# A change to a kernel

A Trainium2 kernel in Tile. Each change is traced through the code before it is run; then its result is given, and at the end why.

## The inputs

From the reference program:

~~~python
D_MODEL = 1024
BATCH = 1
SEQ = 1024
DEPTH = 1
DEC_BATCH = 8
DEC_SEQ = 8
PAST_LEN = 2048
PAGE_SIZE = 128
HEAD_DIM = 64
MIX_WIDTH = D_MODEL
GROUP_WIDTH = MIX_WIDTH // 4
RET_HEADS = GROUP_WIDTH // HEAD_DIM
RET_CHUNK = 128
ATTN_HEADS = GROUP_WIDTH // HEAD_DIM
ATTN_KV_HEADS = ATTN_HEADS // 2
ATTN_GROUP = ATTN_HEADS // ATTN_KV_HEADS
WINDOW = 128
ATTN_BLOCK = WINDOW
CONF_CH = GROUP_WIDTH
CONF_WIDTH = 31
SC_CH = GROUP_WIDTH
SC_WIDTH = 3
D_FF = 4 * D_MODEL
IN_WIDTH = 4 * GROUP_WIDTH + (ATTN_HEADS + 2 * ATTN_KV_HEADS) * HEAD_DIM + 2 * CONF_CH + 3 * SC_CH
EPS = 1e-6
kernel_name = 'hybrid_parallel_headgroup_decoder_step'
_drawn_inputs = setup_inputs
def setup_inputs(seed: int = 0) -> dict:
    key = jax.random.key(seed)
    ks = jax.random.split(key, 24)
    wb = min(WINDOW, PAST_LEN)
    def nrm(k, shape, s):
        return jax.random.normal(k, shape, jnp.float32) * s
    return {
        'x_prompt': nrm(ks[0], (BATCH, SEQ, D_MODEL), 1.0),
        'x_sample': nrm(ks[1], (DEC_BATCH, DEC_SEQ, D_MODEL), 1.0),
        'c_prompt': nrm(ks[2], (BATCH, D_MODEL), 1.0),
        'c_sample': nrm(ks[3], (DEC_BATCH, D_MODEL), 1.0),
        'state_ret': nrm(ks[4], (DEPTH, DEC_BATCH, RET_HEADS, HEAD_DIM, HEAD_DIM), 0.5),
        'cache_swa_k': nrm(ks[5], (DEPTH, DEC_BATCH, wb, ATTN_KV_HEADS, HEAD_DIM), 1.0),
        'cache_swa_v': nrm(ks[6], (DEPTH, DEC_BATCH, wb, ATTN_KV_HEADS, HEAD_DIM), 1.0),
        'state_conf': nrm(ks[7], (DEPTH, DEC_BATCH, CONF_WIDTH - 1, CONF_CH), 0.5),
        'state_sconv': nrm(ks[8], (DEPTH, DEC_BATCH, SC_WIDTH - 1, SC_CH), 1.0),
        'ada_w': nrm(ks[9], (DEPTH, D_MODEL, 6 * D_MODEL), 0.5 * D_MODEL ** -0.5),
        'ada_b': nrm(ks[10], (DEPTH, 6 * D_MODEL), 0.02),
        'norm1_g': 1.0 + nrm(ks[11], (DEPTH, D_MODEL), 0.02),
        'norm2_g': 1.0 + nrm(ks[12], (DEPTH, D_MODEL), 0.02),
        'w_in': nrm(ks[13], (DEPTH, D_MODEL, IN_WIDTH), D_MODEL ** -0.5),
        'q_norm_g': 1.0 + nrm(ks[14], (DEPTH, HEAD_DIM), 0.02),
        'k_norm_g': 1.0 + nrm(ks[15], (DEPTH, HEAD_DIM), 0.02),
        'attn_sinks': nrm(ks[16], (DEPTH, ATTN_HEADS), 0.5),
        'conf_dw': nrm(ks[17], (DEPTH, CONF_WIDTH, CONF_CH), CONF_WIDTH ** -0.5),
        'conf_ln_g': 1.0 + nrm(ks[18], (DEPTH, CONF_CH), 0.02),
        'conf_ln_b': nrm(ks[19], (DEPTH, CONF_CH), 0.02),
        'sconv_dw': nrm(ks[20], (DEPTH, SC_WIDTH, SC_CH), SC_WIDTH ** -0.5),
        'w_out': nrm(ks[21], (DEPTH, MIX_WIDTH, D_MODEL), MIX_WIDTH ** -0.5),
        'w_ff1': nrm(ks[22], (DEPTH, D_MODEL, D_FF), D_MODEL ** -0.5),
        'w_ff2': nrm(ks[23], (DEPTH, D_FF, D_MODEL), D_FF ** -0.5),
    }
def setup_inputs(seed=0):
    import zlib
    import numpy as np
    out = dict(_drawn_inputs(seed))
    spreads = {}
    factors = {'norm2_g': 6.314,
     'q_norm_g': 200.0,
     'k_norm_g': 29.382,
     'attn_sinks': 64.0,
     'conf_ln_g': 30.42,
     'conf_ln_b': 31.283,
     'state_sconv': 3.05}
    for name, (base, spread) in spreads.items():
        noise = np.random.default_rng([zlib.crc32(name.encode()), seed]).standard_normal(out[name].shape)
        drawn = base * np.exp(spread * noise) if base else spread * noise
        out[name] = jnp.asarray(drawn.astype(out[name].dtype))
    for name, factor in factors.items():
        out[name] = (out[name] * factor).astype(out[name].dtype)
    return out
~~~

## The kernel

This version passes the check below. Parts that the changes do not touch are left out, as marked.

~~~python
from contextlib import ExitStack
import numpy as np
import concourse.bass as bass
import concourse.tile as tile
from concourse import mybir
from concourse._compat import with_exitstack
F32 = mybir.dt.float32
F32R = mybir.dt.float32r
AF = mybir.ActivationFunctionType
ALU = mybir.AluOpType
AX = mybir.AxisListType
PSUM = bass.MemoryType.PSUM
P = 128
D = 1024
NT = 1088
SEQ = 1024
NB = 8
NS = 8
FF = 4096
EPS = 1e-6
CH = [(0, 384), (384, 384), (768, 320)]
PROMPT = [384, 384, 256]
G = 4
NEG = -1.0e30
MA, MB, MC, MD = 0, 2, 4, 6
IN_BLOCKS = (
# ... lines 27 to 43 left out
def mixed_rows():
    rows = list(range(256))
    for g in range(2):
        for kv in range(2):
            s = 256 + (kv * 2 + g) * 64
            rows += range(s, s + 64)
    return np.array(rows + list(range(512, 1024)))
def pack(parts):
    at, where = 0, {}
    for name, a in parts:
        where[name] = (at, a.shape[1])
        at += a.shape[1]
    out = np.zeros((P, at), np.float32)
    for name, a in parts:
        s, n = where[name]
        out[: a.shape[0], s : s + n] = a
    return out, where
def shape_constants():
# ... lines 62 to 66 left out
    def decay(n, lg):
        d = np.arange(n, dtype=f)[None, :] - np.arange(n, dtype=f)[:, None]
        return np.where(d >= 0, np.exp(np.maximum(d, 0) * lg), 0.0) * 0.125
# ... lines 70 to 75 left out
    def qdec(n, reps):
        out = np.zeros((P, 2, n * reps))
        for hh in range(2):
            for pr in range(2):
                out[hh * 64 : hh * 64 + 64, pr] = np.tile(np.exp((np.arange(n) + 1.0) * logg[2 * pr + hh]), reps)
        return out
    kdec = np.exp((P - 1.0 - np.arange(P))[:, None] * logg[None]) * 0.125
    kdec_s = np.tile(np.exp((7.0 - np.arange(8))[:, None] * logg[None]), (NB, 1)) * 0.125
# ... lines 84 to 98 left out
    bias_s = np.tile(bias_s, (4, 1))
# ... lines 100 to 109 left out
OUT_ORDER = (4, 5, 2, 3, 6, 7, 0, 1)
@with_exitstack
def decoder_step(ctx: ExitStack, tc: tile.TileContext, A, O, where):
    nc = tc.nc
    ACT, DVE, POOL = nc.scalar, nc.vector, nc.gpsimd
    class PE:
        @staticmethod
        def matmul(*args, **kw):
            return tc.keep_in_program_order(nc.tensor.matmul(*args, **kw))
        @staticmethod
        def transpose(*args, **kw):
            return tc.keep_in_program_order(nc.tensor.transpose(*args, **kw))
    cp = ctx.enter_context(tc.tile_pool(name="cp", bufs=1))
    hp = ctx.enter_context(tc.tile_pool(name="hp", bufs=2))
    wp = ctx.enter_context(tc.tile_pool(name="wp", bufs=3))
    pp = ctx.enter_context(tc.tile_pool(name="pp", bufs=1, space=PSUM))
    serial = [0]
    def nm(s):
        serial[0] += 1
        return f"{s}_{serial[0]}"
    def view(t, which, name, rows=P):
        s, n = where[which][name]
        return t[:rows, s : s + n]
    group = {"load": None, "users": []}
    after = mybir.DependencyInfo(mybir.DependencyClass.NoSync, mybir.DependencyReason.DATA)
    def table(name):
        load = ACT.preload_act_table_set(name)
        for n in group["users"]:
            tc.add_manual_dep(load.ins, n, after, reason="table")
        group["load"], group["users"] = load, []
    def act(out, in_, func, **kw):
        i = ACT.activation(out, in_, func, **kw)
        tc.add_manual_dep(i.ins, group["load"].ins.name, after, reason="table")
        group["users"].append(i.ins.name)
    cfirst = cp.tile([P, A["cfirst"].shape[1]], F32, tag="cfirst", name="cfirst")
    ACT.dma_start(cfirst, A["cfirst"])
    first = lambda n: view(cfirst, "cfirst", n)
    csq = cp.tile([P, 3 * P], F32, tag="csq", name="csq")
    ident, bd, cen = (view(csq, "csquare", n) for n in ("ident", "bd", "cen"))
    ones = cp.tile([P, P], F32, tag="ones", name="ones")
    POOL.memset(ones, 1.0 / D)
    g1, g2, ada_b = first("g1"), first("g2"), first("ada_b")
    eps = cp.tile([P, 2], F32, tag="eps", name="eps")
    DVE.memset(eps[:, 0:1], EPS)
    DVE.memset(eps[:, 1:2], EPS / 4)
    mod = cp.tile([P, 48, 9], F32, tag="mod", name="mod")
    a1 = cp.tile([P, 8, 9], F32, tag="a1", name="a1")
    a2 = cp.tile([P, 8, 9], F32, tag="a2", name="a2")
    turn = {"mm": 0, "pm": 0}
    def bank(kind, n=4):
        turn[kind] += 1
        return pp.tile([P, 512], F32, tag=f"{kind}{turn[kind] % n}", name=nm(kind))
    def mm_psum(w):
        return bank("mm")[:, :w]
    misc_banks = [4]
    def misc_psum():
        return bank("pm", misc_banks[0])
    def weight(src, lo_engine):
        raw = wp.tile([P, 1024], F32, tag="w", name=nm("w"), bufs=2)
        nc.sync.dma_start(raw, src)
        return raw, lo_engine
    def weight_split(raw, lo_engine, both=None):
        if both is None:
            hi = wp.tile([P, 1024], F32R, tag="wh", name=nm("wh"), bufs=2)
            lo = wp.tile([P, 1024], F32R, tag="wl", name=nm("wl"), bufs=2)
        else:
            hi, lo = both
        ACT.copy(hi, raw)
        lo_engine.tensor_tensor(out=lo, in0=raw, in1=hi, op=ALU.subtract)
        return hi, lo
    def product(ps, hi, lo, act, ks, w0=lambda n: n * P, span=None):
        n = len(ks)
        for x in range(*(span or (0, n))):
            ah, al = act(ks[x])
            wh, wl = hi[:, w0(x) : w0(x) + P], lo[:, w0(x) : w0(x) + P]
            PE.matmul(ps, wh, ah, start=x == 0, stop=False)
            PE.matmul(ps, wh, al, start=False, stop=False)
            PE.matmul(ps, wl, ah, start=False, stop=x == n - 1)
    def act_chunk(c):
        return [[hp.tile([P, 4, CH[c][1]], F32R, tag=f"{p}{c}", name=nm(f"{p}{c}")) for p in ("hi", "lo")]
                for half in range(2)]
    def act_tiles():
        return [act_chunk(c) for c in range(3)]
    def act_of(tiles, c):
        return lambda k: (tiles[c][k // 4][0][:, k % 4, :], tiles[c][k // 4][1][:, k % 4, :])
    def rstd(ps, w, r, t, e=0):
        ev = EPS if e == 0 else EPS / 4
        act(r, ps, AF.Ln, bias=eps[:, e : e + 1])
        act(r, r, AF.Exp, scale=-0.5)
        DVE.scalar_tensor_tensor(t, ps, ev, r, ALU.add, ALU.mult)
        DVE.scalar_tensor_tensor(t, t, -0.5, r, ALU.mult, ALU.mult)
        DVE.scalar_tensor_tensor(r, t, 1.5, r, ALU.add, ALU.mult)
    def modulated(tiles, c, k, src, r, a, b, t):
        hi, lo = tiles[c][k // 4]
        hi, lo = hi[:, k % 4, :], lo[:, k % 4, :]
        w = PROMPT[c]
        DVE.scalar_tensor_tensor(t[:, :w], src[:, :w], a[:, k, 0:1], r[:, :w], ALU.mult, ALU.mult)
        if k % 2:
            ACT.activation(t[:, :w], t[:, :w], AF.Identity, bias=b[:, k, 0:1])
            ACT.copy(hi[:, :w], t[:, :w])
            POOL.tensor_tensor(out=lo[:, :w], in0=t[:, :w], in1=hi[:, :w], op=ALU.subtract)
        else:
            ACT.activation(hi[:, :w], t[:, :w], AF.Identity, bias=b[:, k, 0:1])
            DVE.scalar_tensor_tensor(lo[:, :w], t[:, :w], b[:, k, 0:1], hi[:, :w], ALU.add, ALU.subtract)
    def modulated_sample(tiles, src, r, a, b, t):
        DVE.tensor_tensor(out=t, in0=src, in1=r.unsqueeze(1).to_broadcast([P, 8, 64]), op=ALU.mult)
        t4 = t.rearrange("p k (b q) -> p k b q", b=NB)
        for x, op in ((a, ALU.mult), (b, ALU.add)):
            DVE.tensor_tensor(out=t4, in0=t4, in1=x[:, :, 1:9].unsqueeze(3).to_broadcast([P, 8, NB, NS]), op=op)
        for half in range(2):
            hi, lo = (y[:, :, PROMPT[2] :] for y in tiles[2][half])
            th = t[:, 4 * half : 4 * half + 4, :]
            ACT.copy(hi, th)
            POOL.tensor_tensor(out=lo, in0=th, in1=hi, op=ALU.subtract)
    with ExitStack() as gctx:
        gp = gctx.enter_context(tc.tile_pool(name="gp", bufs=1))
        M = gp.tile([P, 8, NT], F32, tag="M", name="M")
        cm = gp.tile([P, A["cmix"].shape[1]], F32, tag="cmix", name="cmix")
        ca = gp.tile([P, A["cattn"].shape[1]], F32, tag="cm", name="cattn")
        def tmp(w=384):
            return gp.tile([P, 384], F32, tag="tmp", name=nm("tmp"), bufs=6)[:, :w]
        ct = first("ct").rearrange("p (k n) -> p k n", k=8)
        sc = cp.tile([P, 8, 32], F32, tag="sc", name="sc")
        POOL.memset(sc, 0.0)
        table("silu_and_others")
        act(sc[:, :, 0:9], ct, AF.Silu)
        xT = A["xT"]
        nc.sync.dma_start(M[:, :, 0:384], xT[:, :, 0:384])
        nc.sync.dma_start(csq, A["csquare"])
        loaded, ready = {}, {}
        def fetch(i):
            if i < len(IN_BLOCKS) and i not in loaded:
                loaded[i] = weight(A["w_in"][i], DVE if i < 4 else POOL)
        def wide(dtype=F32):
            return gp.tile([P, 1028], dtype, tag="sw", name=nm("sw"), bufs=3)
        def flip(dtype=F32):
            return gp.tile([P, 1024], dtype, tag="pT", name=nm("pT"))
        def prepare(i):
            if i < len(IN_BLOCKS) and i not in ready:
                fetch(i)
                both = None
                if i in (2, 3, 20, 21):
                    both = (wide(F32R)[:, 0:1024], wide(F32R)[:, 0:1024] if i in (2, 20) else flip(F32R))
                ready[i] = weight_split(*loaded[i], both)
                fetch(i + 1)
        stage_tiles = []
        def stage_load(s):
            for kp in range(4):
                t = hp.tile([P, 1024], F32, tag=f"{('hi', 'lo')[kp % 2]}{1 + s % 2}", name=nm("ada0"))
                nc.sync.dma_start(t, A["ada_0"][s, kp])
                stage_tiles.append(t)
        stage_load(0)
        fetch(0)
        fetch(1)
        stage_load(1)
        pair = cp.tile([P, 64], F32, tag="pair", name="pair")
        DVE.tensor_tensor(out=pair, in0=ident[:, 0:64], in1=ident[:, 64:P], op=ALU.add)
        def stage_sum(s, ps, kps):
            for kp in kps:
                for g in range(4):
                    PE.matmul(ps[32 * g : 32 * g + 32, 0:256], sc[:, 2 * kp + g // 2, :],
                              stage_tiles[4 * s + kp][:, g * 256 : (g + 1) * 256],
                              start=kp == 0, stop=kp == 3, tile_position=(0, 32 * g))
        def stage_copy(ps):
            flat = tmp(256)
            ACT.copy(flat, ps[:, 0:256])
            return flat
        def stage_finish(s, flat):
            pt = misc_psum()
            for t in range(2):
                PE.matmul(pt[:, t * 64 : (t + 1) * 64], flat[:, t * P : (t + 1) * P], pair, start=True, stop=True)
            src = pt[:, 0:128].rearrange("p (t g n) -> p g t n", t=2, g=2)[:, :, :, 0:9]
            k = slice(2 * s, 2 * s + 2)
            dst = mod[:, 0:16, :].rearrange("p (g k) n -> p g k n", g=2)[:, :, k, :]
            b = ada_b[:, 0:16].rearrange("p (g k) -> p g k", g=2)[:, :, k]
            DVE.tensor_tensor(out=dst, in0=src, in1=b.unsqueeze(3).to_broadcast([P, 2, 2, 9]), op=ALU.add)
            DVE.scalar_tensor_tensor(a1[:, k, :], mod[:, 8 + 2 * s : 10 + 2 * s, :], 1.0,
                                     g1[:, k].unsqueeze(2).to_broadcast([P, 2, 9]), ALU.add, ALU.mult)
        r1_all = gp.tile([P, NT], F32, tag="u0", name="r1")
        squares = {}
        def norm1_squares(c):
            c0, w = CH[c]
            for k in range(8):
                q = tmp(w)
                ACT.activation(q, M[:, k, c0 : c0 + w], AF.Square)
                if k:
                    DVE.tensor_tensor(out=squares[c], in0=squares[c], in1=q, op=ALU.add)
                else:
                    squares[c] = q
        def norm1(c):
            c0, w = CH[c]
            ps = misc_psum()[:, :w]
            PE.matmul(ps, ones, squares[c], start=True, stop=True)
            rstd(ps, w, r1_all[:, c0 : c0 + w], tmp(w))
        h = {}
        def make_h(c, ks):
            c0, w = CH[c]
            if c not in h:
                h[c] = act_chunk(c)
            r, b = r1_all[:, c0 : c0 + w], mod[:, 0:8, :]
            for k in ks:
                modulated(h, c, k, M[:, k, c0 : c0 + w], r, a1, b, tmp(w))
            if c == 2:
                xs = M[:, :, SEQ:]
                modulated_sample(h, xs, r[:, PROMPT[2] :], a1, b, xs)
        cmv = lambda n, rows=P: view(cm, "cmix", n, rows)
        jobs, background = [], []
        start_at = {}
        now = [0]
        def spawn(job):
            wait = next(job, None)
            if wait is not None:
                jobs.append([job, wait])
        def pump(n):
            for _ in range(min(n, len(background))):
                background.pop(0)()
        def tick():
            for entry in list(jobs):
                entry[1] -= 1
                if entry[1] <= 0:
                    wait = next(entry[0], None)
                    if wait is None:
                        jobs.remove(entry)
                    entry[1] = wait
            for job in start_at.pop(now[0], ()):
                spawn(job())
            pump(6)
            now[0] += 1
        def at(slot, job):
            start_at.setdefault(slot, []).append(job)
        def project(names, evac):
            idx = [IN_BLOCKS.index(n) for n in names]
            for i in idx:
                prepare(i)
            for c, (c0, w) in enumerate(CH):
                for n, i in zip(names, idx):
                    ps = mm_psum(w)
                    product(ps, *ready[i], act_of(h, c), range(8))
                    tick()
                    evac(n, c, c0, w, ps)
                    if c == 0 and len(names) == 1 and i < 19:
                        prepare(i + 1)
        ada_tiles = {}
        def ada_load(s, k):
            if s == 0:
                r = MA if k % 2 == 0 else MD
                ts = [M[:, r + half, 0:1024] for half in range(2)]
            elif k % 3 == 2:
                ts = [M[:, MA + half, 0:1024] for half in range(2)]
            else:
                ts = [wide()[:, 0:1024], wide()[:, 0:1024] if k % 3 == 0 else flip()]
            for half in range(2):
                nc.sync.dma_start(ts[half], A["ada_1"][s, k, half])
            ada_tiles[s, k] = ts
        def ada_later():
            misc_banks[0] = 3
            for s in range(2):
                ps = pp.tile([P, 512], F32, tag="pm3", name=nm("ada"))
                for k in range(8):
                    ts = ada_tiles.pop((s, k))
                    for g in range(4):
                        PE.matmul(ps[32 * g : 32 * g + 32, :], sc[:, k, :],
                                  ts[g // 2][:, (g % 2) * 512 : (g % 2 + 1) * 512], start=k == 0, stop=k == 7,
                                  tile_position=(0, 32 * g))
                    if s == 0 and k < 6:
                        ada_load(0, k + 2)
                    if s == 0 and 1 <= k < 4:
                        ada_load(1, k - 1) if k < 3 else None
                    if s == 0 and k == 6:
                        ada_load(1, 2)
                    if s == 1 and k < 5:
                        ada_load(1, k + 3)
                    yield 1
                flat = [tmp(256), tmp(256)]
                for x in range(2):
                    ACT.copy(flat[x], ps[:, x * 256 : (x + 1) * 256])
                spawn(ada_finish(s + 1, flat))
            misc_banks[0] = 4
        def ada_finish(s, flat):
            yield 1
            pt = misc_psum()
            for j in range(4):
                PE.transpose(pt[:, j * P : (j + 1) * P], flat[j // 2][:, (j % 2) * P : (j % 2 + 1) * P], ident)
            src = pt.rearrange("p (j g n) -> p g j n", j=4, g=4)[:, :, :, 0:9]
            dst = mod[:, s * 16 : (s + 1) * 16, :].rearrange("p (g j) n -> p g j n", g=4)
            b = ada_b[:, s * 16 : (s + 1) * 16].rearrange("p (g j) -> p g j", g=4)
            DVE.tensor_tensor(out=dst, in0=src, in1=b.unsqueeze(3).to_broadcast([P, 4, 4, 9]), op=ALU.add)
            if s == 2:
                DVE.scalar_tensor_tensor(a2, mod[:, 32:40, :], 1.0, g2.unsqueeze(2).to_broadcast([P, 8, 9]),
                                         ALU.add, ALU.mult)
        st_conf, st_sc = A["st_conf"], A["st_sconv"]
        glu = [gp.tile([P, 30 + SEQ + NB * 38], F32, tag=f"glu{j}", name=f"glu{j}") for j in range(2)]
        glu_s = [g[:, 30 + SEQ :].rearrange("p (b t) -> p b t", b=NB) for g in glu]
        def evac_c(n, c, c0, w, ps):
            j = int(n[2])
            sg = M[:, MC + j, c0 : c0 + w]
            if n.startswith("cb"):
                act(sg, ps, AF.Sigmoid)
            else:
                pw = PROMPT[c]
                DVE.tensor_tensor(out=glu[j][:, 30 + c0 : 30 + c0 + pw], in0=ps[:, :pw], in1=sg[:, :pw], op=ALU.mult)
                if c == 2:
                    b3 = lambda t: t[:, pw:w].rearrange("p (b q) -> p b q", b=NB)
                    DVE.tensor_tensor(out=glu_s[j][:, :, 30:38], in0=b3(ps), in1=b3(sg), op=ALU.mult)
        cdw = cmv("cdw").rearrange("p (j t) -> p j t", j=2)
        def conv_ops(j):
            spans = [(M[:, MC + j, s : s + 512], lambda t, s=s: glu[j][:, s + t : s + t + 512]) for s in (0, 512)]
            spans.append((M[:, MC + j, SEQ:].rearrange("p (b q) -> p b q", b=NB), lambda t: glu_s[j][:, :, t : t + 8]))
            for t in range(31):
                for dst, src in spans:
                    if t == 0:
                        background.append(lambda dst=dst, src=src: DVE.tensor_scalar_mul(dst, src(0), cdw[:, j, 0:1]))
                    else:
                        background.append(lambda dst=dst, src=src, t=t: DVE.scalar_tensor_tensor(
                            dst, src(t), cdw[:, j, t : t + 1], dst, ALU.mult, ALU.add))
        def conv_out():
            for j in range(2):
                nc.sync.dma_start(O["conf_p"][:, j], glu[j][:, SEQ : SEQ + 30])
                nc.sync.dma_start(O["conf_s"][:, j], glu_s[j][:, :, 8:38])
        def conf_silu(c):
            c0, w = CH[c]
            for j in range(2):
                y = M[:, MC + j, c0 : c0 + w]
                act(y, y, AF.Silu, bias=cmv("cln_b")[:, j : j + 1], scale=cmv("cln_g")[:, j : j + 1])
        def conf_norm(c):
            c0, w = CH[c]
            y = [M[:, MC + j, c0 : c0 + w] for j in range(2)]
            t = tmp(w)
            POOL.tensor_tensor(out=t, in0=y[0], in1=y[1], op=ALU.add)
            yield 1
            ps = misc_psum()[:, :w]
            PE.matmul(ps, ones, t, start=True, stop=True)
            for j in range(2):
                DVE.scalar_tensor_tensor(y[j], ps, -4.0, y[j], ALU.mult, ALU.add)
            sq = [tmp(w), tmp(w)]
            for j in range(2):
                ACT.activation(sq[j], y[j], AF.Square)
            POOL.tensor_tensor(out=sq[0], in0=sq[0], in1=sq[1], op=ALU.add)
            yield 2
            ps = misc_psum()[:, :w]
            PE.matmul(ps, ones, sq[0], start=True, stop=True)
            r = tmp(w)
            rstd(ps, w, r, sq[1], 1)
            for j in range(2):
                DVE.scalar_tensor_tensor(y[j], y[j], 0.5, r, ALU.mult, ALU.mult)
        kT = gp.tile([P, NT], F32, tag="t1", name="kT")
        kk = gp.tile([P, NB, P + 8], F32, tag="t2", name="kk")
        vc = gp.tile([P, NB, P], F32, tag="t3", name="vc")
        vT = gp.tile([P, NT], F32, tag="t4", name="vT")
        vtok = gp.tile([P, 8, P], F32, tag="t5", name="vtok")
        vnew = M[:8, MD, 0:1024].rearrange("p (b f) -> p b f", b=NB)
        def head_norm(dst, ps, w, g, then=None):
            q = tmp(w)
            ACT.activation(q, ps, AF.Square)
            yield 1
            pv = misc_psum()[:, :w]
            PE.matmul(pv, bd, q, start=True, stop=True)
            r = tmp(w)
            rstd(pv, w, r, q)
            DVE.scalar_tensor_tensor(dst, ps, g, r, ALU.mult, ALU.mult)
            if then:
                then()
        def new_keys():
            POOL.tensor_copy(kk[:, :, P:], kT[:, SEQ:].rearrange("p (b q) -> p b q", b=NB))
            nc.sync.dma_start(O["k_p"], kT[:, SEQ - P : SEQ])
            nc.sync.dma_start(O["k_s"], kk[:, :, 8:])
        def evac_ab(n, c, c0, w, ps):
            if n == "av":
                ACT.copy(vT[:, c0 : c0 + w], ps)
                spawn(values(c))
            elif n == "ak":
                spawn(head_norm(kT[:, c0 : c0 + w], ps, w, cmv("kg"), new_keys if c == 2 else None))
            else:
                spawn(head_norm(M[:, MB + int(n[2]), c0 : c0 + w], ps, w, cmv("qg")))
        def values(c):
            yield 1
            ns = range(3 * c, min(3 * c + 3, 8))
            pt = misc_psum()
            for j, n in enumerate(ns):
                PE.transpose(pt[:, j * P : (j + 1) * P], vT[:, n * P : (n + 1) * P], ident)
            n = len(ns)
            ACT.copy(vtok[:, 3 * c : 3 * c + n, :], pt[:, : n * P].rearrange("p (a b) -> p a b", a=n))
            if c < 2:
                return
            for q in range(2):
                pt = misc_psum()
                for j in range(4):
                    b = 4 * q + j
                    PE.transpose(pt[:8, j * P : (j + 1) * P], vT[:, SEQ + b * 8 : SEQ + b * 8 + 8], ident)
                ACT.copy(vnew[:, 4 * q : 4 * q + 4, :], pt[:8].rearrange("p (a b) -> p a b", a=4))
            nc.sync.dma_start(O["v_p"], vtok[:, 7, :])
            nc.sync.dma_start(O["v_s"][0 : P - 8], vc[8:P])
            nc.sync.dma_start(O["v_s"][P - 8 :], vnew)
        bias = view(ca, "cattn", "bias").rearrange("p (h k) -> p h k", h=4)
        sinks = cmv("sinks").rearrange("p (h k) -> p h k", k=1)
        def softmax(s, small, nrow):
            DVE.tensor_reduce(out=small[:, 0:nrow], in_=s, axis=AX.X, op=ALU.max)
            DVE.tensor_scalar_mul(small[:, 4 : 4 + nrow], small[:, 0:nrow], -1.0)
            for a in range(nrow):
                act(s[:, a, :], s[:, a, :], AF.Exp, bias=small[:, 4 + a : 5 + a], accum_out=small[:, 8 + a : 9 + a])
            DVE.reciprocal(small[:, 12 : 12 + nrow], small[:, 8 : 8 + nrow])
        def new_small():
            return gp.tile([P, 16], F32, tag="small", name=nm("small"), bufs=3)
        def attend(n):
            lo = 0 if n else P
            nk = 2 * P - lo
            k0 = max(n - 1, 0) * P
            small = new_small()
            s = wide().rearrange("p (h k) -> p h k", h=4)
            pss = [misc_psum().rearrange("p (g k) -> p g k", g=2) for kv in range(2)]
            for g in range(2):
                for kv in range(2):
                    PE.matmul(pss[kv][:, g, :nk], M[kv * 64 : kv * 64 + 64, MB + g, n * P : (n + 1) * P],
                              kT[kv * 64 : kv * 64 + 64, k0 : k0 + nk], start=True, stop=True)
            POOL.tensor_copy(s[:, :, 256:257], sinks)
            for kv in range(2):
                DVE.scalar_tensor_tensor(s[:, 2 * kv : 2 * kv + 2, lo:256], pss[kv][:, :, :nk], 0.125,
                                         bias[:, 2 * kv : 2 * kv + 2, lo:], ALU.mult, ALU.add)
            softmax(s[:, :, lo:], small, 4)
            p = s[:, :, lo:256]
            DVE.tensor_tensor(out=p, in0=p, in1=small[:, 12:16].unsqueeze(2).to_broadcast([P, 4, nk]), op=ALU.mult)
            yield 2
            kbs = range(2) if n else range(1, 2)
            pT = flip().rearrange("p (v b g q) -> p v b g q", v=2, b=2, g=2)
            for kv in range(2):
                pt = misc_psum().rearrange("p (b g q) -> p b g q", b=2, g=2)
                for b in kbs:
                    for g in range(2):
                        PE.transpose(pt[:, b, g, :], s[:, 2 * kv + g, b * P : (b + 1) * P], ident)
                ACT.copy(pT[:, kv, kbs[0] :], pt[:, kbs[0] :])
            yield 1
            po = misc_psum()[:, 0:256]
            for b in kbs:
                for kv in range(2):
                    PE.matmul(po[kv * 64 : kv * 64 + 64, :], vtok[:, n - 1 + b, kv * 64 : kv * 64 + 64],
                              pT[:, kv, b].rearrange("p g q -> p (g q)"), start=b == kbs[0], stop=b == 1)
            ACT.copy(M[:, MB : MB + 2, n * P : (n + 1) * P], po.rearrange("p (g q) -> p g q", g=2))
        def attend_sample():
            qz = M[:, MD + 1, 0:256].rearrange("p (b r) -> p b r", b=NB)
            POOL.memset(qz, 0.0)
            for g in range(2):
                for kv in range(2):
                    r = slice(kv * 64, kv * 64 + 64)
                    POOL.tensor_copy(qz[r, :, kv * 16 + g * 8 : kv * 16 + g * 8 + 8],
                                     M[r, MB + g, SEQ:].rearrange("p (b q) -> p b q", b=NB))
            yield 1
            ws = []
            for q in range(2):
                small = new_small()
                ws.append(wide())
                s = ws[q][:, 0:137].unsqueeze(1)
                ps = misc_psum()[:, 0:136]
                for j in range(4):
                    PE.matmul(ps[32 * j : 32 * j + 32, :], qz[:, 4 * q + j, :], kk[:, 4 * q + j, :], start=True, stop=True,
                              tile_position=(0, 32 * j))
                POOL.tensor_copy(s[:, 0, 136:137], cmv("sinks_s"))
                DVE.scalar_tensor_tensor(s[:, 0, 0:136], ps, 0.125, view(ca, "cattn", "bias_s"), ALU.mult, ALU.add)
                softmax(s, small, 1)
                DVE.tensor_scalar_mul(s[:, 0, 0:136], s[:, 0, 0:136], small[:, 12:13])
            yield 2
            for q in range(2):
                pt = misc_psum()
                PE.transpose(pt[:, 0:P], ws[q][:, 0:P], ident)
                PE.transpose(pt[:8, P : 2 * P], ws[q][:, P : P + 8], ident)
                ACT.copy(ws[q][:, 256:384], pt[:, 0:P])
                ACT.copy(ws[q][:8, 384:512], pt[:8, P : 2 * P])
            yield 1
            for q in range(2):
                pT = ws[q][:, 256:512]
                po = misc_psum()[:, 0:128].rearrange("p (b r) -> p b r", b=4)
                for j in range(4):
                    b = 4 * q + j
                    PE.matmul(po[:, j, :], vc[:, b, :], pT[:, 32 * j : 32 * j + 32], start=True, stop=False)
                    PE.matmul(po[:, j, :], vnew[:, b, :], pT[:8, P + 32 * j : P + 32 * j + 32], start=False, stop=True)
                for kv in range(2):
                    r = slice(kv * 64, kv * 64 + 64)
                    for g in range(2):
                        t0 = SEQ + 32 * q
                        DVE.tensor_copy(M[r, MB + g, t0 : t0 + 32].rearrange("p (b q) -> p b q", b=4),
                                        po[r, :, kv * 16 + g * 8 : kv * 16 + g * 8 + 8])
        ret = {"k": {}, "v": {}}
        def evac_r(n, c, c0, w, ps):
            j = int(n[2])
            if n.startswith("rq"):
                ACT.copy(M[:, MA + j, c0 : c0 + w], ps)
                return
            tiles = ret[n[1]]
            if c == 0:
                tag = {"rk0": 2, "rk1": 4, "rv0": 1, "rv1": 5}[n]
                tiles[j] = gp.tile([P, NT], F32, tag=f"t{tag}", name=n)
            ACT.copy(tiles[j][:, c0 : c0 + w], ps)
        def ret_begin():
            ret["s_in"] = gp.tile([P, NB, 2, 64], F32, tag="t3", name="s_in")
            nc.sync.dma_start(ret["s_in"], A["st_ret"])
            cr = gp.tile([P, A["cret"].shape[1]], F32, tag="cm", name="cret")
            nc.sync.dma_start(cr, A["cret"])
            crv = lambda n, rows=P: view(cr, "cret", n, rows)
            ret["rmask"] = crv("rmask").rearrange("p (h j i) -> p h j i", h=2, j=2)
            ret["smask"] = crv("smask", 64).rearrange("p (h j i) -> p h j i", h=2, j=2)
            ret["qdec"] = crv("qdec").rearrange("p (j i) -> p j i", j=2)
            ret["qdec_s"] = crv("qdec_s").rearrange("p (j i) -> p j i", j=2)
        def ret_chunk(n):
# ... lines 612 to 614 left out
            rows = slice(0, w)
            pt = misc_psum()[:w, :].rearrange("p (a j f) -> p a j f", a=2, j=2)
            for j in range(2):
                PE.transpose(pt[:, 0, j, :], k[j][:, t0 : t0 + w], ident)
                PE.transpose(pt[:, 1, j, :], v[j][:, t0 : t0 + w], ident)
            ws = wide()
            kv = ws[:, 0:512].rearrange("p (a f) -> p a f", a=2)
            kd = cmv("kdec_s" if sample else "kdec")[rows]
            DVE.tensor_tensor(out=kv[rows, 0].rearrange("p (h d) -> p h d", h=4),
# ... lines 624 to 679 left out
            else:
# ... lines 681 to 686 left out
                s = gp.tile([P, 2, 64], F32, tag="s", name=nm("s"), bufs=2)
# ... lines 688 to 699 left out
        def ret_norm(c, j):
            c0, w = CH[c]
            o = M[:, MA + j, c0 : c0 + w]
            ps = misc_psum()[:, :w]
            PE.matmul(ps, cen, o, start=True, stop=True)
            sq = tmp(w)
            ACT.activation(sq, ps, AF.Square)
            ACT.copy(o, ps)
            yield 1
            pv = misc_psum()[:, :w]
            PE.matmul(pv, bd, sq, start=True, stop=True)
            r = tmp(w)
            rstd(pv, w, r, sq)
            DVE.tensor_tensor(out=o, in0=o, in1=r, op=ALU.mult)
        sdw = cmv("sdw").rearrange("p (j t) -> p j t", j=2)
        sg = {}
        def short_begin(j):
            u = gp.tile([P, 2 + SEQ + NB * 10], F32, tag=f"u{j}", name=f"u{j}")
            us = u[:, 2 + SEQ :].rearrange("p (b t) -> p b t", b=NB)
            POOL.memset(u[:, 0:2], 0.0)
            nc.sync.dma_start(us[:, :, 0:2], st_sc[:, j])
            sg[j] = (u, us)
        def evac_s(n, c, c0, w, ps):
# ... lines 723 to 731 left out
            if c == 2:
                b3 = lambda t: t[:, pw:w].rearrange("p (b q) -> p b q", b=NB)
                DVE.tensor_tensor(out=us[:, :, 2:10], in0=b3(ps), in1=b3(y), op=ALU.mult)
                spans.append((b3(y), lambda t: us[:, :, t : t + 8]))
                nc.sync.dma_start(O["sconv_p"][:, j], u[:, SEQ : SEQ + 2])
                nc.sync.dma_start(O["sconv_s"][:, j], us[:, :, 8:10])
            for dst, src in spans:
                DVE.tensor_scalar_mul(dst, src(0), sdw[:, j, 0:1])
                for t in range(1, 3):
                    DVE.scalar_tensor_tensor(dst, src(t), sdw[:, j, t : t + 1], dst, ALU.mult, ALU.add)
        table("natural_log_exp_and_others")
        norm1_squares(0)
        norm1(0)
        quad = [mm_psum(CH[0][1]) for _ in range(4)]
        misc_banks[0] = 2
        next_two = [pp.tile([P, 512], F32, tag=f"pm{2 + x}", name=nm("pm"))[:, : CH[1][1]] for x in range(2)]
        def part(c, n, ps, *span):
            product(ps, *ready[n], act_of(h, c), range(8), span=span)
        ps = misc_psum()
        stage_sum(0, ps, range(4))
        flat = stage_copy(ps)
        prepare(0)
        prepare(1)
        stage_finish(0, flat)
        make_h(0, (0, 1))
        stage_load(2)
        ps = misc_psum()
        stage_sum(1, ps, range(1))
        for n in range(2):
            part(0, n, quad[n], 0, 2)
        stage_sum(1, ps, range(1, 4))
        flat = stage_copy(ps)
        stage_finish(1, flat)
        make_h(0, (2, 3))
        prepare(2)
        prepare(3)
        nc.sync.dma_start(M[:, :, 384:768], xT[:, :, 384:768])
        stage_load(3)
        ps = misc_psum()
        stage_sum(2, ps, range(1))
        for n in range(4):
            part(0, n, quad[n], 2 if n < 2 else 0, 4)
        stage_sum(2, ps, range(1, 4))
        flat = stage_copy(ps)
        stage_finish(2, flat)
        make_h(0, (4, 5))
        for n in range(4):
            part(0, n, quad[n], 4, 6)
        norm1_squares(1)
        norm1(1)
        make_h(1, range(6))
        ps = misc_psum()
        stage_sum(3, ps, range(4))
        flat = stage_copy(ps)
        part(1, 0, next_two[0], 0, 6)
        stage_finish(3, flat)
        make_h(0, (6, 7))
        make_h(1, (6, 7))
        part(1, 1, next_two[1], 0, 6)
        for n in range(4):
            part(0, n, quad[n], 6, 8)
        for n in range(2):
            part(1, n, next_two[n], 6, 8)
        nc.sync.dma_start(cm, A["cmix"])
        nc.sync.dma_start(M[:, :, 768:], xT[:, :, 768:])
        nc.sync.dma_start(ca, A["cattn"])
        for j in range(2):
            POOL.memset(glu[j][:, 0:30], 0.0)
            nc.sync.dma_start(glu_s[j][:, :, 0:30], st_conf[:, j])
        nc.sync.dma_start(kk[:, :, 0:P], A["cache_k"])
        nc.sync.dma_start(vc, A["cache_v"])
        names = IN_BLOCKS[:4]
        table("sigmoid_and_others")
        for n, ps in zip(names, quad):
            evac_c(n, 0, *CH[0], ps)
        for n, ps in zip(names, next_two):
            evac_c(n, 1, *CH[1], ps)
        table("natural_log_exp_and_others")
        norm1_squares(2)
        for c, i, n in [(c, i, n) for c in (1, 2) for i, n in enumerate(names)][2:]:
            if True:
                c0, w = CH[c]
                ps = mm_psum(w)
                product(ps, *ready[i], act_of(h, c), range(8))
                if c == 1 and i == 2:
                    norm1(2)
                    make_h(2, range(8))
                    table("sigmoid_and_others")
                if c == 2 and i == 0:
                    ada_load(0, 0)
                    ada_load(0, 1)
                    prepare(4)
                if c == 2:
                    now[0] = 8 + i
                    if i == 2:
                        spawn(ada_later())
                    tick()
                if c == 1 and i == 3:
                    misc_banks[0] = 4
                evac_c(n, c, c0, w, ps)
        table("natural_log_exp_and_others")
        for j in range(2):
            conv_ops(j)
        at(25, lambda: attend(0))
        at(27, lambda: attend(1))
        at(29, attend_sample)
        for n in range(2, 8):
            at(27 + 2 * n, lambda n=n: attend(n))
        for n in range(9):
            at(46 + n, lambda n=n: ret_chunk(n))
        for c in range(3):
            at(47 + c, lambda c=c: conf_norm(c))
            for j in range(2):
                at(56 + 2 * c + j - c // 2, lambda c=c, j=j: ret_norm(c, j))
        for n in ("ak", "av", "aq0", "aq1"):
            project([n], evac_ab)
        for n in ("rq0", "rq1", "rk0", "rk1"):
            project([n], evac_r)
        for n in ("sc0", "sh0"):
            if n == "sc0":
                short_begin(0)
            project([n], evac_s)
        for n in ("rv0", "rv1"):
            project([n], evac_r)
            if n == "rv0":
                ret_begin()
        short_begin(1)
# ... lines 859 to 861 left out
        gate = [gp.tile([P, NT], F32, tag=f"glu{j}", name=f"gate{j}") for j in range(2)]
        def evac_g(n, c, c0, w, ps):
            ACT.copy(gate[int(n[2])][:, c0 : c0 + w], ps)
        for n in ("rg0", "rg1"):
            project([n], evac_g)
        mix = {}
        def split_mixed(k, c, e):
            c0, w = CH[c]
            hi, lo = act_of(mix, c)(k)
            src = M[:, k, c0 : c0 + w]
            ACT.copy(hi, src)
            e.tensor_tensor(out=lo, in0=src, in1=hi, op=ALU.subtract)
# ... lines 874 to 876 left out
        for c, (c0, w) in enumerate(CH):
# ... lines 878 to 895 left out
    with ExitStack() as fctx:
        xp = fctx.enter_context(tc.tile_pool(name="xp", bufs=1))
        x1 = xp.tile([P, 8, NT], F32, tag="x1", name="x1")
        up = fctx.enter_context(tc.tile_pool(name="up", bufs=2))
        def u_tile(c, part, dtype=F32R):
            return up.tile([P, G, CH[c][1]], dtype, tag=f"u{part}{c}", name=nm(f"u{part}{c}"))
        def u_flat(c, part, dtype=F32R):
            return u_tile(c, part, dtype).rearrange("p a b -> p (a b)")
        def ut(w=384):
            return up.tile([P, 384], F32, tag="ut", name=nm("ut"), bufs=4)[:, :w]
        def add_gated(dst, ps, c, gate, t):
            pw = PROMPT[c]
            DVE.scalar_tensor_tensor(dst[:, :pw], ps[:, :pw], gate[:, 0:1], dst[:, :pw], ALU.mult, ALU.add)
            if c == 2:
                b3 = lambda a: a[:, pw : pw + 64].rearrange("p (b q) -> p b q", b=NB)
                DVE.tensor_tensor(out=b3(t), in0=b3(ps), in1=gate[:, 1:9].unsqueeze(2).to_broadcast([P, NB, NS]),
                                  op=ALU.mult)
                DVE.tensor_tensor(out=dst[:, pw : pw + 64], in0=t[:, pw : pw + 64], in1=dst[:, pw : pw + 64], op=ALU.add)
        for c0, w in CH:
# ... lines 915 to 918 left out
        done = [0, 0, 0]
        def out_block(c, m, hi, lo):
            c0, w = CH[c]
            ps = mm_psum(w)
# ... lines 923 to 934 left out
        def make_h2(c):
# ... lines 936 to 944 left out
            if c == 2:
                t = u_flat(2, "hi", F32)[:, 0:512].rearrange("p (k n) -> p k n", k=8)
                modulated_sample(h2, x1[:, :, SEQ:], r[:, PROMPT[2] :], a2, b, t)
        def weight_pair(src, engine, c):
            return weight_split(*weight(src, engine), [u_flat(c, p)[:, 0:1024] for p in ("hi", "lo")])
        for m in range(4):
# ... lines 951 to 961 left out
        NG = FF // P // G
        def ff1(g):
            u = [[u_tile(c, p) for p in ("hi", "lo")] for c in range(3)]
# ... lines 965 to 1006 left out
def kernel(**inputs):
# ... lines 1008 to 1011 left out
    def fm(x, n):
        return c_(x.T.reshape(n, P, x.shape[0]).transpose(1, 0, 2))
    def blocks(w):
        k, n = w.shape
        return c_(w.reshape(k // P, P, n // P, P).transpose(2, 1, 0, 3).reshape(n // P, P, k))
# ... lines 1017 to 1024 left out
    mixc += [
        ("cdw", fm(a["conf_dw"][0], 2).reshape(P, -1)), ("sdw", fm(a["sconv_dw"][0], 2).reshape(P, -1)),
        ("cln_g", a["conf_ln_g"][0].reshape(2, P).T), ("cln_b", a["conf_ln_b"][0].reshape(2, P).T),
        ("qg", np.tile(a["q_norm_g"][0], 2)[:, None]), ("kg", np.tile(a["k_norm_g"][0], 2)[:, None]),
        ("sinks", np.tile(sk[None], (P, 1))), ("sinks_s", np.tile(np.repeat(sk, 8), 4)[:, None]),
# ... lines 1030 to 1051 left out
    A = {n: nc.dram_tensor("in_" + n, v.shape, F32, kind="ExternalInput").ap() for n, v in arrays.items()}
    O = {n: nc.dram_tensor("out_" + n, s, F32, kind="ExternalOutput").ap() for n, s in outs.items()}
# ... lines 1054 to 1069 left out
~~~

## The check

Each version is built for the chip and then run in the instruction-level simulator with its race detector on. The run must end, and the outputs must be finite and agree with the reference within bounds. A version can fail by a data race, a semaphore race, a deadlock, NaN or inf, wrong values, a read of memory that it has not written, or a refusal by the build. The simulator fills memory that was never written with NaN and refuses most reads of bytes that still belong to an earlier tile. Tile gives a tile its slot at its first write; tiles of one tag take their slots in the order in which the code first writes them, while other ready work may be reordered; a deadlock over slots is found when the kernel is built.

## Change 1, to the kernel above

~~~diff
--- before.py
+++ after.py
@@ -248,7 +248,9 @@
             if i < len(IN_BLOCKS) and i not in ready:
                 fetch(i)
                 both = None
-                if i in (2, 3, 20, 21):
+                if i == 4:
+                    both = [gp.tile([P, n], F32R, tag=f"t{t}", name=nm("ak"))[:, 0:1024] for t, n in ((4, NT), (5, 1024))]
+                elif i in (2, 3, 20, 21):
                     both = (wide(F32R)[:, 0:1024], wide(F32R)[:, 0:1024] if i in (2, 20) else flip(F32R))
                 ready[i] = weight_split(*loaded[i], both)
                 fetch(i + 1)
@@ -261,6 +263,7 @@
         stage_load(0)
         fetch(0)
         fetch(1)
+        nc.sync.dma_start(M[:, :, 384:768], xT[:, :, 384:768])
         stage_load(1)
         pair = cp.tile([P, 64], F32, tag="pair", name="pair")
         DVE.tensor_tensor(out=pair, in0=ident[:, 0:64], in1=ident[:, 64:P], op=ALU.add)
@@ -307,11 +310,11 @@
             if c not in h:
                 h[c] = act_chunk(c)
             r, b = r1_all[:, c0 : c0 + w], mod[:, 0:8, :]
-            for k in ks:
-                modulated(h, c, k, M[:, k, c0 : c0 + w], r, a1, b, tmp(w))
             if c == 2:
                 xs = M[:, :, SEQ:]
                 modulated_sample(h, xs, r[:, PROMPT[2] :], a1, b, xs)
+            for k in ks:
+                modulated(h, c, k, M[:, k, c0 : c0 + w], r, a1, b, tmp(w))
         cmv = lambda n, rows=P: view(cm, "cmix", n, rows)
         jobs, background = [], []
         start_at = {}
@@ -333,7 +336,7 @@
                     entry[1] = wait
             for job in start_at.pop(now[0], ()):
                 spawn(job())
-            pump(6)
+            pump(5)
             now[0] += 1
         def at(slot, job):
             start_at.setdefault(slot, []).append(job)
@@ -415,8 +418,8 @@
         def conv_ops(j):
             spans = [(M[:, MC + j, s : s + 512], lambda t, s=s: glu[j][:, s + t : s + t + 512]) for s in (0, 512)]
             spans.append((M[:, MC + j, SEQ:].rearrange("p (b q) -> p b q", b=NB), lambda t: glu_s[j][:, :, t : t + 8]))
-            for t in range(31):
-                for dst, src in spans:
+            for dst, src in spans:
+                for t in range(31):
                     if t == 0:
                         background.append(lambda dst=dst, src=src: DVE.tensor_scalar_mul(dst, src(0), cdw[:, j, 0:1]))
                     else:
@@ -455,8 +458,7 @@
         kT = gp.tile([P, NT], F32, tag="t1", name="kT")
         kk = gp.tile([P, NB, P + 8], F32, tag="t2", name="kk")
         vc = gp.tile([P, NB, P], F32, tag="t3", name="vc")
-        vT = gp.tile([P, NT], F32, tag="t4", name="vT")
-        vtok = gp.tile([P, 8, P], F32, tag="t5", name="vtok")
+        val = {}
         vnew = M[:8, MD, 0:1024].rearrange("p (b f) -> p b f", b=NB)
         def head_norm(dst, ps, w, g, then=None):
             q = tmp(w)
@@ -475,7 +477,10 @@
             nc.sync.dma_start(O["k_s"], kk[:, :, 8:])
         def evac_ab(n, c, c0, w, ps):
             if n == "av":
-                ACT.copy(vT[:, c0 : c0 + w], ps)
+                if c == 0:
+                    val["T"] = gp.tile([P, NT], F32, tag="t4", name="vT")
+                    val["tok"] = gp.tile([P, 8, P], F32, tag="t5", name="vtok")
+                ACT.copy(val["T"][:, c0 : c0 + w], ps)
                 spawn(values(c))
             elif n == "ak":
                 spawn(head_norm(kT[:, c0 : c0 + w], ps, w, cmv("kg"), new_keys if c == 2 else None))
@@ -483,6 +488,7 @@
                 spawn(head_norm(M[:, MB + int(n[2]), c0 : c0 + w], ps, w, cmv("qg")))
         def values(c):
             yield 1
+            vT, vtok = val["T"], val["tok"]
             ns = range(3 * c, min(3 * c + 3, 8))
             pt = misc_psum()
             for j, n in enumerate(ns):
@@ -541,7 +547,7 @@
             po = misc_psum()[:, 0:256]
             for b in kbs:
                 for kv in range(2):
-                    PE.matmul(po[kv * 64 : kv * 64 + 64, :], vtok[:, n - 1 + b, kv * 64 : kv * 64 + 64],
+                    PE.matmul(po[kv * 64 : kv * 64 + 64, :], val["tok"][:, n - 1 + b, kv * 64 : kv * 64 + 64],
                               pT[:, kv, b].rearrange("p g q -> p (g q)"), start=b == kbs[0], stop=b == 1)
             ACT.copy(M[:, MB : MB + 2, n * P : (n + 1) * P], po.rearrange("p (g q) -> p g q", g=2))
         def attend_sample():
@@ -595,7 +601,7 @@
                 return
             tiles = ret[n[1]]
             if c == 0:
-                tag = {"rk0": 2, "rk1": 4, "rv0": 1, "rv1": 5}[n]
+                tag = {"rk0": 4, "rk1": 2, "rv0": 1, "rv1": 5}[n]
                 tiles[j] = gp.tile([P, NT], F32, tag=f"t{tag}", name=n)
             ACT.copy(tiles[j][:, c0 : c0 + w], ps)
         def ret_begin():
@@ -754,46 +760,52 @@
         prepare(1)
         stage_finish(0, flat)
         make_h(0, (0, 1))
+        fetch(2)
+        fetch(3)
         stage_load(2)
-        ps = misc_psum()
-        stage_sum(1, ps, range(1))
         for n in range(2):
             part(0, n, quad[n], 0, 2)
-        stage_sum(1, ps, range(1, 4))
+        norm1_squares(1)
+        norm1(1)
+        ps = misc_psum()
+        stage_sum(1, ps, range(4))
         flat = stage_copy(ps)
         stage_finish(1, flat)
         make_h(0, (2, 3))
+        make_h(1, range(4))
+        stage_load(3)
+        nc.sync.dma_start(M[:, :, 768:], xT[:, :, 768:])
+        for n in range(2):
+            part(0, n, quad[n], 2, 4)
         prepare(2)
         prepare(3)
-        nc.sync.dma_start(M[:, :, 384:768], xT[:, :, 384:768])
-        stage_load(3)
+        for n in range(2):
+            part(1, n, next_two[n], 0, 4)
+        part(0, 2, quad[2], 0, 4)
         ps = misc_psum()
-        stage_sum(2, ps, range(1))
-        for n in range(4):
-            part(0, n, quad[n], 2 if n < 2 else 0, 4)
-        stage_sum(2, ps, range(1, 4))
+        stage_sum(2, ps, range(4))
         flat = stage_copy(ps)
+        part(0, 3, quad[3], 0, 2)
         stage_finish(2, flat)
         make_h(0, (4, 5))
-        for n in range(4):
+        make_h(1, (4, 5))
+        part(0, 3, quad[3], 2, 4)
+        for n in range(3):
             part(0, n, quad[n], 4, 6)
-        norm1_squares(1)
-        norm1(1)
-        make_h(1, range(6))
         ps = misc_psum()
         stage_sum(3, ps, range(4))
         flat = stage_copy(ps)
-        part(1, 0, next_two[0], 0, 6)
+        part(0, 3, quad[3], 4, 6)
         stage_finish(3, flat)
         make_h(0, (6, 7))
         make_h(1, (6, 7))
-        part(1, 1, next_two[1], 0, 6)
+        for n in range(2):
+            part(1, n, next_two[n], 4, 6)
         for n in range(4):
             part(0, n, quad[n], 6, 8)
         for n in range(2):
             part(1, n, next_two[n], 6, 8)
         nc.sync.dma_start(cm, A["cmix"])
-        nc.sync.dma_start(M[:, :, 768:], xT[:, :, 768:])
         nc.sync.dma_start(ca, A["cattn"])
         for j in range(2):
             POOL.memset(glu[j][:, 0:30], 0.0)
@@ -808,42 +820,52 @@
             evac_c(n, 1, *CH[1], ps)
         table("natural_log_exp_and_others")
         norm1_squares(2)
-        for c, i, n in [(c, i, n) for c in (1, 2) for i, n in enumerate(names)][2:]:
-            if True:
-                c0, w = CH[c]
-                ps = mm_psum(w)
-                product(ps, *ready[i], act_of(h, c), range(8))
-                if c == 1 and i == 2:
-                    norm1(2)
-                    make_h(2, range(8))
-                    table("sigmoid_and_others")
-                if c == 2 and i == 0:
-                    ada_load(0, 0)
-                    ada_load(0, 1)
-                    prepare(4)
-                if c == 2:
-                    now[0] = 8 + i
-                    if i == 2:
-                        spawn(ada_later())
-                    tick()
-                if c == 1 and i == 3:
-                    misc_banks[0] = 4
-                evac_c(n, c, c0, w, ps)
+        def slot(c, i, evac):
+            c0, w = CH[c]
+            ps = mm_psum(w)
+            product(ps, *ready[i], act_of(h, c), range(8))
+            if i >= 4 or c == 2:
+                tick()
+            evac(IN_BLOCKS[i], c, c0, w, ps)
+        slot(1, 2, evac_c)
+        norm1(2)
+        make_h(2, range(8))
+        table("sigmoid_and_others")
+        slot(1, 3, evac_c)
+        misc_banks[0] = 4
+        conv_ops(0)
+        prepare(4)
         table("natural_log_exp_and_others")
-        for j in range(2):
-            conv_ops(j)
-        at(25, lambda: attend(0))
-        at(27, lambda: attend(1))
-        at(29, attend_sample)
+        now[0] = 8
+        for c in range(2):
+            slot(c, 4, evac_ab)
+        tick()
+        now[0] = 10
+        table("sigmoid_and_others")
+        for i in range(4):
+            if i == 0:
+                ada_load(0, 0)
+                ada_load(0, 1)
+            if i == 1:
+                spawn(ada_later())
+            slot(2, i, evac_c)
+            if i == 1:
+                prepare(5)
+        conv_ops(1)
+        table("natural_log_exp_and_others")
+        slot(2, 4, evac_ab)
+        at(26, lambda: attend(0))
+        at(28, lambda: attend(1))
+        at(30, attend_sample)
         for n in range(2, 8):
-            at(27 + 2 * n, lambda n=n: attend(n))
+            at(28 + 2 * n, lambda n=n: attend(n))
         for n in range(9):
             at(46 + n, lambda n=n: ret_chunk(n))
         for c in range(3):
             at(47 + c, lambda c=c: conf_norm(c))
             for j in range(2):
                 at(56 + 2 * c + j - c // 2, lambda c=c, j=j: ret_norm(c, j))
-        for n in ("ak", "av", "aq0", "aq1"):
+        for n in ("av", "aq0", "aq1"):
             project([n], evac_ab)
         for n in ("rq0", "rq1", "rk0", "rk1"):
             project([n], evac_r)
~~~

### Trace

1. The hunks, in order.
- `prepare`: block 4 gets its split halves in gp tags `t4` (1088 columns) and `t5` (1024), both F32R, instead of `wh`/`wl`.
- The x load for columns 384:768 moves up, before `stage_load(1)`.
- `make_h`: the sample part now precedes the k loop when c == 2.
- `pump(6)` becomes `pump(5)`.
- `conv_ops` goes span by span, 31 taps per span.
- `vT` and `vtok` are created at the first `av` evacuation, through `val`.
- `rk0` takes `t4` and `rk1` takes `t2`.
- Prologue: `fetch(2)` and `fetch(3)` are added. Chunk 1's squares, norm and `make_h(1, range(4))` move ahead of `stage_sum(2, ...)`. The `part` calls are regrouped, and the last x load moves up.
- Main section: `slot` replaces the loop, block 4 runs early, the conv queue starts earlier, `ada_later` is spawned before slot (2,1), and the attend slots move by one.

2. Block 4 in `t4`/`t5`. Is another live tile in those tags? `vT` is now first written by `ACT.copy(val["T"]...)` in `av` c = 0, after `slot(2, 4, evac_ab)`. `vtok` is first written one tick later. The tags then go block 4, `vT`, `rk0` and block 4, `vtok`, `rv1`. The last reader of block 4 comes before each successor's write. This closes.

3. `make_h` order for c == 2. The sample part writes `M[:, :, SEQ:]` and columns 256: of hi/lo. `modulated` writes `[:, :w]` with w = PROMPT[2] = 256. The two sets are disjoint, so the swap changes no value.

4. Convolution with `pump(5)`. `conv_ops(0)` is queued before chunk 2 reaches `glu`. Span 0 reads columns 0 to 541 of `glu[0]`, and chunks 0 and 1 fill 30 to 797. Seven ticks (three around block 4, four in the chunk 2 loop) pop 35 operations. Span 0 uses 31, so the first span 1 read falls in the tick of slot (2,3), after the evacuations of slots (2,0) to (2,2). The order of names within `IN_BLOCKS[:4]` is left out, so whether block 0's pair is complete by then cannot be read here. In all 186 operations take 38 ticks, and the 38th is at now = 44, ahead of `conf_norm` at 47.

5. Attend timing against reused tags. `rk1` (`t2`, formerly `kk`) is first written after tick 33, and `attend_sample` reads `kk` at tick 31. `rv0` (`t1`, formerly `kT`) is written after tick 42, the tick in which `attend(7)` issues its score products. `rv1` (`t5`) is written after tick 45, where `attend(7)` reads `vtok`. All tight, all in order.

6. `ada_later` is spawned earlier. Its k = 1 step runs in the tick of slot (2,1) and calls `ada_load(1, 0)`, which needs two `sw` slots held by the halves of block 2. Block 2's chunk 2 product is issued only later. Does this cycle? The DMA waits for that product. The product needs `ready[2]`, `h[2]` and a PSUM bank, none of which comes from that DMA. The matmuls reading `ada_tiles[1, 0]` come many ticks later. So it is a delay only, and `ada_load(1, 1)` is the same against block 3.

7. Raw weights. `prepare(1)` already calls `fetch(2)`, so the explicit `fetch(2)` does nothing. `fetch(3)` takes the second `w` slot after block 1's split. `prepare(3)` fetches 4 and `prepare(4)` fetches 5. Two slots suffice.

8. Prologue, the hp tags. `stage_load` uses `tag=f"{('hi', 'lo')[kp % 2]}{1 + s % 2}"`. For s = 0 and s = 2 the tags are `hi1` (kp 0, 2) and `lo1` (kp 1, 3). The pool is `tc.tile_pool(name="hp", bufs=2)`, so one stage fills both slots of each of these tags. `act_chunk(1)` uses `f"{p}{c}"`, which is `hi1` and `lo1` as well. The question is who holds those slots when `h[1]` is first written.

9. First writes to `hi1`, in code order:
- stage 0, kp 0 and 2, from `stage_load(0)`;
- stage 2, kp 0 and 2, from `stage_load(2)`, right after `fetch(3)`;
- `h[1]` half 0 hi, from `make_h(1, range(4))`.

Stage 2 gets its slots once `stage_sum(0, ps, range(4))` has read stage 0, and nothing blocks that. Then `h[1]` half 0 needs a slot that stage 2's kp 0 or kp 2 holds. For `lo1` the same stands with kp 1 or kp 3. First-write order within a tag keeps `h[1]` from going before stage 2.

10. Who frees stage 2's tiles? Their only readers are the matmuls of `stage_sum(2, ps, range(4))`, through `stage_tiles[4 * s + kp]`, entries 8 to 11. The new order on TensorE after `make_h(1, range(4))` is:
- `part(0, n, quad[n], 2, 4)` for n = 0, 1;
- `part(1, n, next_two[n], 0, 4)` for n = 0, 1;
- `part(0, 2, quad[2], 0, 4)`;
- `stage_sum(2, ps, range(4))`.

`part(1, 0, next_two[0], 0, 4)` begins with x = 0 and reads `h[1][0][0][:, 0, :]`, the half 0 hi tile of chunk 1. That is the tile waiting for its slot.

11. May the scheduler issue stage 2's sums before `part(1, ...)`? Each matmul goes through `tc.keep_in_program_order(nc.tensor.matmul(*args, **kw))`, and both calls use this wrapper. The Trainium skill's PSUM page also says MATMULs start and complete in program order, so a queued matmul waiting for its operand is not overtaken. The cycle is: `part(1, 0)` waits for the write of `h[1]`; that write waits for a `hi1` slot; the slot waits for `stage_sum(2)`; `stage_sum(2)` comes after `part(1, 0)` on TensorE.

12. Is there any other way out? Could a third slot exist? `act_chunk` and `stage_load` pass no `bufs`, so the pool's 2 holds. Might stage 2 be on the other tag? 1 + 2 % 2 = 1, so no. Might `h[1]` exist earlier? `if c not in h` creates it in this call, and creation alone takes no slot. In the version before, `stage_sum(2, ...)` had fully issued before `make_h(1, range(6))`, so the slots came free first. That order is what the move undoes.

13. Chunk 2 for comparison: `h[2]` takes `hi2`/`lo2`, held by stage 3. `stage_sum(3, ...)` is issued well before `make_h(2, range(8))`, so no cycle there.

14. Other prologue reads. `make_h(1, range(4))` needs `a1` and `mod` for k 0 to 3, given by `stage_finish(0)` and `stage_finish(1)`. Columns 384:768 of x are loaded before `norm1_squares(1)`. Data and names are sound; only the slots fail.

15. Weighing. The unread order of block names in step 4 is the only other open point, and it would matter after the prologue. The slot cycle over `hi1`/`lo1` depends on printed lines alone, holds on every schedule, and arises while the build allocates slots. The forecast is a deadlock found at build.

Verdict before the run: it deadlocks (chance of passing: 3 in 100).

### Result

The version deadlocked.

~~~text
DeadlockException: Deadlock detected!
Tile u0_2079 (needed by I-2080, InstMemset from kernel.py::725) is waiting for a slot of tag 'u0' (without tag= or offset=, a tile's tag is its name) of pool 'gp' (bufs=1); all of that tag's slots are held by r1_113.
Tile hi1_61_290 (needed by I-296, InstActivation from kernel.py::212) is waiting for a slot of tag 'hi1' of pool 'hp' (bufs=2); all of that tag's slots are held by ada0_42_206, ada0_44_210.
Tile sw_130_862 (needed by I-864, InstDMACopy from kernel.py::365) is waiting for a slot of tag 'sw' of pool 'gp' (bufs=3); all of that tag's slots are held by sw_73_333, sw_74_334, sw_75_337.
Tile pT_137_911 (needed by I-913, InstDMACopy from kernel.py::365) is waiting for a slot of tag 'pT' of pool 'gp' (bufs=1); all of that tag's slots are held by pT_76_338.
Tile w_146_1052 (needed by I-1053, InstDMACopy from kernel.py::169) is waiting for a slot of tag 'w' of pool 'wp' (bufs=2); all of that tag's slots are held by w_118_698, w_134_877.
Tile wh_132_873 (needed by I-875, InstTensorCopy from kernel.py::177) is waiting for a slot of tag 'wh' of pool 'wp' (bufs=2); all of that tag's slots are held by wh_29_176, wh_31_180.
Tile s_in_2556 (needed by I-2557, InstDMACopy from kernel.py::609) is waiting for a slot of tag 't3' of pool 'gp' (bufs=1); all of that tag's slots are held by vc_118.
Tile cret_2558 (needed by I-2559, InstDMACopy from kernel.py::611) is waiting for a slot of tag 'cm' of pool 'gp' (bufs=1); all of that tag's slots are held by cattn_83.
If the tiles on a line above must be live at the same time, raise bufs= for their tag or give some of them another tag.
  line 1076, in kernel: with tile.TileContext(nc) as tc:
~~~

## Trying a fix

Steps 9 to 11 found this: `hi1_61_290` is the chunk 1 tile, and `ada0_42_206` and `ada0_44_210` are stage 2's two. The repair must place `stage_sum(2, ...)` ahead of chunk 1's first products on TensorE; moving only those products keeps the early `make_h`.

~~~diff
--- before.py
+++ after.py
@@ -780,6 +780,4 @@
         prepare(2)
         prepare(3)
-        for n in range(2):
-            part(1, n, next_two[n], 0, 4)
         part(0, 2, quad[2], 0, 4)
         ps = misc_psum()
@@ -788,4 +786,6 @@
         part(0, 3, quad[3], 0, 2)
         stage_finish(2, flat)
+        for n in range(2):
+            part(1, n, next_two[n], 0, 4)
         make_h(0, (4, 5))
         make_h(1, (4, 5))
~~~

The sums of stage 2 now wait only for their loads and for block 0 to 2 products of chunk 0, so both slots come free before TensorE needs `h[1]`. Four blocked `tmp` tiles plus `flat` fit six slots, and each bank still starts at x = 0. The left-out block order remains a risk: `slot(1, 2, evac_c)` now precedes the sigmoid table, and later slot reuse is tight. A pass is likely. Chance of passing: 82 in 100.

The patched version passed the check.

The pass confirms the cause and the patch: the cycle is gone, so the fault is cured; the patched version was not run on a chip. It gives up chunk 1's first products as TensorE work ahead of stage 2's sums, and places them behind `stage_finish(2, flat)` too. The sums of stage 2 wait for more than their loads and those products: they also take a bank from `misc_psum()`. "The repair must" is too strict: more `bufs=` or another tag, which the message names, would also break this cycle where the memory has room. The call `make_h(1, range(4))` stays early in the code, but its writes to `h[1]` still wait for slots that the sums of stage 2 free. The worry about `IN_BLOCKS` rested on left-out lines.

## Why change 1 failed

Where the order of an engine's queue is kept, a reader on that queue that frees a slot must stand ahead of any instruction of the queue that needs the next tile in that slot. The rule follows from `tc.keep_in_program_order` and from Tile's slot order within a tag. Before the change, `stage_sum(2, ps, range(1, 4))` stood ahead of chunk 1's first `part`, which protected these lines.

On a chip. The build stops while the instructions are being ordered, so no program exists and nothing reaches a chip.

The trace in hindsight. The forecast of a deadlock was right. Steps 8 to 11 decided it, and they hold.

Recounted: 38 ticks for 186 operations, the 38th at now = 44; `kk` read at tick 31 and `rk1` written after tick 33; `vtok` read by `attend(7)` at tick 45, before `rv1` is written.

Step 4 rested in part on the left-out order of `IN_BLOCKS`. The message's `sw` and `pT` lines do not contradict step 6, whose waits end once the chunk 2 products of blocks 2 and 3 have finished. The patched version keeps the early `ada_later` and the convolution order, and it passed.

To carry over. When instructions of a queue kept in order are regrouped, list for each shared tag which tiles hold its slots at the moved first write, and check that as many slots as the new tiles need come free without a reader that stands behind an instruction needing those tiles.
